# Pool-engine constant set-up and the Pool/DMA fold of the AdaLN modulation partial sums

A Trainium2 kernel in raw Bass, reviewed for correctness before it was run.

## The reference

~~~python
import jax, jax.numpy as jnp
from jax import lax
import numpy as np
D_MODEL = 1024
BATCH = 1
SEQ = 512
DEPTH = 1
EPS = 1e-6
N_SUB = 3
D_FF = 2816
CHUNK = 64
HG_HEADS = 4
HG_DK = 128
HG_DV = 128
HG_QK = HG_HEADS * HG_DK
HG_WIDTH = HG_HEADS * HG_DV
GLA_HEADS = 4
GLA_DK = 64
GLA_DV = 128
GLA_K = GLA_HEADS * GLA_DK
GLA_V = GLA_HEADS * GLA_DV
GLA_RANK = 16
GLA_NORMALIZER = 16.0
IN_SPLITS = (HG_QK, HG_QK, HG_WIDTH, HG_WIDTH,
             GLA_K, GLA_K, GLA_V, GLA_V, GLA_RANK,
             D_MODEL, D_MODEL)
IN_WIDTH = sum(IN_SPLITS)
IN_OFFSETS = tuple(int(o) for o in np.cumsum(IN_SPLITS)[:-1])
kernel_name = 'hybrid_hgrn2_gla_macaron_adaln'
def rms_norm(x, gain):
    xf = x.astype(jnp.float32)
    y = xf * lax.rsqrt(jnp.mean(xf * xf, axis=-1, keepdims=True) + EPS)
    return (y * gain.astype(jnp.float32)).astype(x.dtype)
def modulate(h, shift, scale):
    return h * (1 + scale[:, None, :]) + shift[:, None, :]
def swiglu(h, w_in, w_down):
    gate, up = jnp.split(h @ w_in, 2, axis=-1)
    return (jax.nn.silu(gate) * up) @ w_down
def to_heads(t, n_heads):
    b, s, w = t.shape
    return t.reshape(b, s, n_heads, w // n_heads).transpose(0, 2, 1, 3)
def from_heads(t):
    b, h, s, d = t.shape
    return t.transpose(0, 2, 1, 3).reshape(b, s, h * d)
def chunked_gated_linear_attention(q, k, v, log_a):
    b_, h_, t_, dk = q.shape
    dv = v.shape[-1]
    n = t_ // CHUNK
    def to_chunks(t):
        return jnp.moveaxis(t.astype(jnp.float32).reshape(b_, h_, n, CHUNK, t.shape[-1]), 2, 0)
    qc, kc, vc, gc = to_chunks(q), to_chunks(k), to_chunks(v), to_chunks(log_a)
    causal = jnp.tril(jnp.ones((CHUNK, CHUNK), dtype=bool))[:, :, None]
    def step(state, inp):
        qi, ki, vi, gi = inp
        b = jnp.cumsum(gi, axis=-2)
        o_inter = jnp.einsum('bhtk,bhkv->bhtv', qi * jnp.exp(b), state)
        diff = b[:, :, :, None, :] - b[:, :, None, :, :]
        decay = jnp.exp(jnp.where(causal, diff, -jnp.inf))
        scores = jnp.einsum('bhtk,bhsk,bhtsk->bhts', qi, ki, decay)
        o = o_inter + jnp.einsum('bhts,bhsv->bhtv', scores, vi)
        b_last = b[:, :, -1:, :]
        k_dec = ki * jnp.exp(b_last - b)
        state = (jnp.exp(b_last[:, :, 0, :])[..., None] * state
                 + jnp.einsum('bhsk,bhsv->bhkv', k_dec, vi))
        return state, o
    s0 = jnp.zeros((b_, h_, dk, dv), jnp.float32)
    _, o = lax.scan(step, s0, (qc, kc, vc, gc))
    return jnp.moveaxis(o, 0, 2).reshape(b_, h_, t_, dv)
def hgrn2_branch(q, f, i, g, lower_bound, norm_gain):
    dtype = i.dtype
    qf = jax.nn.silu(q.astype(jnp.float32))
    forget = lower_bound + (1 - lower_bound) * jax.nn.sigmoid(f.astype(jnp.float32))
    o = chunked_gated_linear_attention(to_heads(qf, HG_HEADS), to_heads(1 - forget, HG_HEADS),
                                       to_heads(i, HG_HEADS), to_heads(jnp.log(forget), HG_HEADS))
    o = rms_norm(o, norm_gain) * jax.nn.silu(to_heads(g, HG_HEADS).astype(jnp.float32))
    return from_heads(o).astype(dtype)
def gla_branch(q, k, v, g, gk_low, w_gk_up, b_gk_up, norm_gain):
    dtype = v.dtype
    gk = gk_low @ w_gk_up + b_gk_up
    log_a = jax.nn.log_sigmoid(gk.astype(jnp.float32)) / GLA_NORMALIZER
    qs = q.astype(jnp.float32) * (GLA_DK ** -0.5)
    o = chunked_gated_linear_attention(to_heads(qs, GLA_HEADS), to_heads(k, GLA_HEADS),
                                       to_heads(v, GLA_HEADS), to_heads(log_a, GLA_HEADS))
    o = rms_norm(o, norm_gain) * jax.nn.silu(to_heads(g, GLA_HEADS).astype(jnp.float32))
    return from_heads(o).astype(dtype)
def setup_inputs(seed: int = 0) -> dict:
    key = jax.random.key(seed)
    ks = jax.random.split(key, 20)
    D = D_MODEL
    def w(k, shape, fan_in, s=1.0):
        return jax.random.normal(k, shape, jnp.float32) * (s * fan_in ** -0.5)
    return {
        'x': jax.random.normal(ks[0], (BATCH, SEQ, D), jnp.float32),
        'c': jax.random.normal(ks[1], (BATCH, D), jnp.float32),
        'w_ada': w(ks[2], (DEPTH, D, N_SUB * 3 * D), D, 0.5),
        'b_ada': 0.02 * jax.random.normal(ks[3], (DEPTH, N_SUB * 3 * D), jnp.float32),
        'norm_gains': 1.0 + 0.02 * jax.random.normal(ks[4], (DEPTH, N_SUB, D), jnp.float32),
        'ffn1_w_in': w(ks[5], (DEPTH, D, 2 * D_FF), D),
        'ffn1_w_down': w(ks[6], (DEPTH, D_FF, D), D_FF),
        'w_in_mix': w(ks[7], (DEPTH, D, IN_WIDTH), D),
        'w_gk_up': w(ks[8], (DEPTH, GLA_RANK, GLA_K), GLA_RANK),
        'b_gk_up': 0.1 * jax.random.normal(ks[9], (DEPTH, GLA_K), jnp.float32),
        'lb_logits': 0.5 * jax.random.normal(ks[10], (DEPTH + 1, HG_QK), jnp.float32),
        'hg_norm': 1.0 + 0.02 * jax.random.normal(ks[11], (DEPTH, HG_DV), jnp.float32),
        'gla_norm': 1.0 + 0.02 * jax.random.normal(ks[12], (DEPTH, GLA_DV), jnp.float32),
        'w_up_hg': w(ks[13], (DEPTH, HG_WIDTH, D), HG_WIDTH),
        'w_up_gla': w(ks[14], (DEPTH, GLA_V, D), GLA_V),
        'w_out': w(ks[15], (DEPTH, D, D), D),
        'ffn2_w_in': w(ks[16], (DEPTH, D, 2 * D_FF), D),
        'ffn2_w_down': w(ks[17], (DEPTH, D_FF, D), D_FF),
        'final_norm': 1.0 + 0.02 * jax.random.normal(ks[18], (D,), jnp.float32),
    }
def reference(x, c, w_ada, b_ada, norm_gains, ffn1_w_in, ffn1_w_down, w_in_mix,
              w_gk_up, b_gk_up, lb_logits, hg_norm, gla_norm, w_up_hg, w_up_gla,
              w_out, ffn2_w_in, ffn2_w_down, final_norm):
    b_, _, d = x.shape
    lower_bounds = jnp.cumsum(jax.nn.softmax(lb_logits.astype(jnp.float32), axis=0), axis=0)
    cond = jax.nn.silu(c)
    for l in range(DEPTH):
        mod = (cond @ w_ada[l] + b_ada[l]).reshape(b_, N_SUB, 3, d)
        h = modulate(rms_norm(x, norm_gains[l, 0]), mod[:, 0, 0], mod[:, 0, 1])
        x = x + 0.5 * mod[:, 0, 2][:, None, :] * swiglu(h, ffn1_w_in[l], ffn1_w_down[l])
        h = modulate(rms_norm(x, norm_gains[l, 1]), mod[:, 1, 0], mod[:, 1, 1])
        proj = h @ w_in_mix[l]
        (hq, hf, hi, hg, gq, gk, gv, gg, g_low, r_hg, r_gla) = jnp.split(proj, IN_OFFSETS, axis=-1)
        y_hg = hgrn2_branch(hq, hf, hi, hg, lower_bounds[l], hg_norm[l])
        y_gla = gla_branch(gq, gk, gv, gg, g_low, w_gk_up[l], b_gk_up[l], gla_norm[l])
        merged = (jax.nn.sigmoid(r_hg) * (y_hg @ w_up_hg[l])
                  + jax.nn.sigmoid(r_gla) * (y_gla @ w_up_gla[l]))
        x = x + mod[:, 1, 2][:, None, :] * (merged @ w_out[l])
        h = modulate(rms_norm(x, norm_gains[l, 2]), mod[:, 2, 0], mod[:, 2, 1])
        x = x + 0.5 * mod[:, 2, 2][:, None, :] * swiglu(h, ffn2_w_in[l], ffn2_w_down[l])
    return rms_norm(x, final_norm)
_drawn_inputs = setup_inputs
def setup_inputs(seed=0):
    import zlib
    import numpy as np
    out = dict(_drawn_inputs(seed))
    spreads = {}
    factors = {'b_ada': 3.137,
     'norm_gains': 8.0,
     'b_gk_up': 8.0,
     'lb_logits': 8.0,
     'hg_norm': 8.0,
     'gla_norm': 8.0,
     'final_norm': 2.906}
    for name, (base, spread) in spreads.items():
        noise = np.random.default_rng([zlib.crc32(name.encode()), seed]).standard_normal(out[name].shape)
        drawn = base * np.exp(spread * noise) if base else spread * noise
        out[name] = __import__('jax').numpy.asarray(drawn.astype(out[name].dtype))
    for name, factor in factors.items():
        out[name] = (out[name] * factor).astype(out[name].dtype)
    return out
~~~

## The kernel before

This version failed with a data race:

~~~text
RaceCondition: Serialization hazard (Pool instruction with Q7 core 0 writing SBUF partitions 32-47 then Pool instruction with Q7 core 2 writing SBUF partitions 32-47): the earlier instruction is Pool instruction #12 and engine Pool is only synchronized with Pool instructions through #10 when the current instruction issues; two Q7 cores both reading, or both writing, the same 16 SBUF partitions at the same time can corrupt data and hang the Pool engine (seen on trn2 hardware). Make the Pool engine wait for the earlier instruction's completion before it issues the current one.
Earlier instruction:
I-381 :  PL Memset out=[dt.float32@GSEL_set+129:[[4, 32], [1, 1]]] mode=Const constant=1065353216  update:S[folded]++1
Current instruction:
I-384 :  PL TensorScalarAffineSelect out=[dt.float32@IDENT_set:[[128, 128], [1, 128]]] in=[R[Pool_val_1065353216_385], dt.float32@IDENT_set:[[128, 128], [1, 128]]] base=0 pattern=[[-1, 128]] channel_multiplier=1 compare_op=AluOpType.not_equal fill_value=nan  update:S[consts]++1
~~~

Parts that the change does not touch are left out, as marked.

~~~python
from contextlib import ExitStack
import concourse.bass as bass
from concourse import mybir
def trunk_program(nc, x, c, w_ada, b_ada, norm_gains, ffn1_w_in, ffn1_w_down, w_in_mix, w_gk_up, b_gk_up,
                  lb_logits, hg_norm, gla_norm, w_up_hg, w_up_gla, w_out, ffn2_w_in, ffn2_w_down,
                  final_norm, out):
    F32, F32R, BF16, I8 = mybir.dt.float32, mybir.dt.float32r, mybir.dt.bfloat16, mybir.dt.int8
    ACT, ALU = mybir.ActivationFunctionType, mybir.AluOpType
    ds = bass.ds
    P = 128
    T = x.shape[1]
    D = x.shape[2]
    DB = D // P
    TT = T // P
    FF = ffn1_w_down.shape[1]
    FB = FF // P
    CW = 256
    NP = FF // CW
    CHUNK = 64
    NC = T // CHUNK
    HEADS = 4
    EPS = 1e-6
    UNIT = DB * CW
    AW = 512
    LN_FLOOR = 2.0 ** -63
# ... lines 26 to 29 left out
    HQ, HF, HI, HG, GQ, GK, GV, GG, GLOW, RHG, RGLA = at
    N_F1IN = 0
    N_F1DOWN = N_F1IN + 2 * NP
    N_MIX = N_F1DOWN + 11
    MIX = [("hf", HF, 0), ("hq", HQ, 0), ("vh", HI, 0), ("gh", HG, 0), ("hf", HF, 1), ("hq", HQ, 1),
           ("vh", HI, 1), ("gh", HG, 1), ("low", GLOW, 0), ("gk", GK, 0), ("gq", GQ, 0), ("vg", GV, 0),
           ("gg", GG, 0), ("vg", GV, 1), ("gg", GG, 1)]
    N_END = N_MIX + len(MIX)
    N_OUT = N_END + 12
# ... lines 39 to 43 left out
    RANK = 16
    ctx = ExitStack()
    with ctx:
        def sb(name, shape, dt=F32):
            return ctx.enter_context(nc.sbuf_tensor(name, shape, dt))
        def sem(name):
            return ctx.enter_context(nc.semaphore(name))
        X = sb("X", [P, DB, T])
        RAW = [sb(f"RAW{s}", [P, UNIT]) for s in range(2)]
        WH = [sb(f"WH{s}", [P, UNIT], F32R) for s in range(2)]
        WL = [sb(f"WL{s}", [P, UNIT], F32R) for s in range(2)]
        S = sb("S", [P, T])
        PT = sb("PT", [P, 124])
        PST = sb("PST", [124, P])
        MOD = sb("MOD", [P, 9 * DB])
        AV = sb("AV", [P, 4, DB])
        GATE = sb("GATE", [P, 3, DB])
        COND = sb("COND", [P, DB])
        IDENT = sb("IDENT", [P, P])
        ONES = sb("ONES", [P, P])
        MASKF = sb("MASKF", [P, 64])
        MASK = sb("MASK", [P, 6, 64], I8)
        MASKD = sb("MASKD", [P, P], I8)
        RST = sb("RST", [P, T], BF16)
        R4 = sb("R4", [P, TT])
        SS = sb("SS", [P, TT])
        SHD = sb("SHD", [P, DB // 2])
        EPST = sb("EPST", [P, 1])
        LB = sb("LB", [P, HEADS])
        OML = sb("OML", [P, HEADS])
        LBD = sb("LBD", [P, HEADS])
        GT = sb("GT", [P, 2, NC])
        FT = sb("FT", [P, 2, NC])
        GKW = sb("GKW", [RANK, 256])
        GSEL = sb("GSEL", [P, 4])
        H_BYTES = DB * T * 4
        ARENA = 106496
# ... lines 81 to 84 left out
        HO = ARENA
        HH = place("HH", [P, DB, T], HO, F32R)
        HL = place("HL", [P, DB, T], HO + H_BYTES, F32R)
        OUTT = place("OUTT", [P, TT, D], HO)
        UH = place("UH", [P, FB, T], 0, F32R)
        UL = place("UL", [P, FB, T], FB * T * 4, F32R)
        NT = 2 * FB * T * 4 - 8192
        SG = place("SG", [P, 2, T], 2 * FB * T * 4)
        RMS = place("RMS", [P, T], 104448)
        TNH = place("TNH", [P, 4, T // 2], 94208)
        UF = place("UF", [P, FB, T], FB * T * 4)
        UF_FROM = 5
        TN3 = place("TN3", [P, DB, T], 4096)
        TS = place("TS", [P, 4, 4, T // 2], 53248)
        TH = place("TH", [P, 3, 4, T // 2], 2 * UF_FROM * T * 4, F32R)
        TL = place("TL", [P, 3, 4, T // 2], 2 * UF_FROM * T * 4 + 12288, F32R)
        SW = place("SW", [P, 4, 4 * P], 98304)
        P5 = place("P5", [P, 2, T // 2], 94208)
        LAST_K = (FB - 16, DB)
        LRAW = [place("LRAW0", [P, LAST_K[0], CW], HO + 2 * 2048), place("LRAW1", [P, LAST_K[1], CW], HO)]
        LWH = [place("LWH0", [P, LAST_K[0], CW], HO + 5 * 2048, F32R), place("LWH1", [P, LAST_K[1], CW], HO + 4 * 2048, F32R)]
        LWL = [place("LWL0", [P, LAST_K[0], CW], HO + H_BYTES + 5 * 2048, F32R),
               place("LWL1", [P, LAST_K[1], CW], HO + H_BYTES + 4 * 2048, F32R)]
        ADAW = [[place(f"ADAW{u}{s}", [P, 2, AW], o) for s, o in enumerate(at_)] for u, at_ in enumerate(
            ((94208, 98304, HO + H_BYTES, HO + H_BYTES + 4096), (32768, 36864, 40960, 45056)))]
        LATE_PIECE = 13
        YF = [place(f"YF{s}", [P, T], 94208 + 2048 * s) for s in range(2)]
        ACC = [place("ACC0", [P, AW], 102400), place("ACC1", [P, AW], HO + H_BYTES + 8192)]
        FOLD_IN = place("FOLD_IN", [P, 4, P], HO)
        FOLD = place("FOLD", [P, P], HO + 2048)
        ADA0 = place("ADA0", [P, 2, DB, 2, AW], 0)
        XST = place("XST", [P, TT, D], 65536)
        ACC_FIRST = [place("ACC_FIRSTa", [P, 2 * AW], NT), place("ACC_FIRSTb", [P, 2 * AW], 2 * FB * T * 4)]
        TN0 = place("TN0", [P, DB, T], HO + H_BYTES)
        RMS0 = place("RMS0", [P, T], HO + H_BYTES + (DB - 1) * T * 4)
        DIAG = place("DIAG", [P, TT, P], 104448)
        QHG = place("QHG", [P, HEADS, T], 0)
        KHG = place("KHG", [P, HEADS, T], 8192)
        CHG = place("CHG", [P, HEADS, T], 16384)
        VHG = place("VHG", [P, TT, 512], 24576)
        QGL = place("QGL", [P, 2, T], 32768)
        KGL = place("KGL", [P, 2, T], 36864)
        CGL = place("CGL", [P, 2, T], 40960)
        VGL = place("VGL", [P, TT, 512], 45056)
        GO = place("GO", [P, 2 * HEADS, T], 53248)
        KP = place("KP", [P, 6, T], 69632)
        SC = place("SC", [P, TT * 640], 81920)
        QP = place("QP", [P, 6, T // 2], 92160)
        QU = place("QU", [P, T], 98304)
        KL = place("KL", [P, T], 100352)
        W256 = place("W256", [P, T], 102400)
        W512 = place("W512", [P, T], 104448)
        YH = [place("YHh", [P, HEADS, T], 8192, F32R), place("YHg", [P, HEADS, T], 0, F32R)]
        YL = [place("YLh", [P, HEADS, T], 16384, F32R), place("YLg", [P, HEADS, T], 24576, F32R)]
        MH = place("MH", [P, DB, T], 53248, F32R)
        ML = place("ML", [P, DB, T], 69632, F32R)
        RG = [place(f"RG{s}", [P, 2, T], 86016 + 4096 * s) for s in range(2)]
        PS = ctx.enter_context(nc.psum_tensor("PS", [P, 8, 512], F32))
        PC_C, PC_BADA, PC_GAIN, PC_FINAL, PC_HGN, PC_GLN, PC_BGK, PC_LB = 0, 8, 80, 104, 112, 113, 114, 116
# ... lines 144 to 166 left out
        ada_red = sem("ada_red")
        fold_in, half_fold, folded = sem("fold_in"), sem("half_fold"), sem("folded")
        mod_ready = sem("mod_ready")
        xready = sem("xready")
        sq_ready, sacc = sem("sq_ready"), sem("sacc")
        ssq_done = sem("ssq_done")
        x_ln, x_rms = sem("x_ln"), sem("x_rms")
        av_ready, t_ready = sem("av_ready"), sem("t_ready")
        h_hi, h_lo = sem("h_hi"), sem("h_lo")
        silu_done, umul_done = sem("silu_done"), sem("umul_done")
        u_hi, u_lo = sem("u_hi"), sem("u_lo")
        mix_evac = sem("mix_evac")
        sc_clear = sem("sc_clear")
        gk_mm, gk_abs, gk_ln = sem("gk_mm"), sem("gk_abs"), sem("gk_ln")
        gk_sub = sem("gk_sub")
        logf, cum = sem("logf"), sem("cum")
        diffs, kl_diff = sem("diffs"), sem("kl_diff")
        gtab = sem("gtab")
        exps, prep = sem("exps"), sem("prep")
        score_done = sem("score_done")
        near_done, evac_v = sem("near_done"), sem("evac_v")
        evac_a = sem("evac_a")
        pv_done = sem("pv_done")
        sq_o, og_done = sem("sq_o"), sem("og_done")
        n_done, rs_ln, rs_ready = sem("n_done"), sem("rs_ln"), sem("rs_ready")
        yf_ready, y_hi, y_lo = sem("yf_ready"), sem("y_hi"), sem("y_lo")
        sig_done, merge = sem("sig_done"), sem("merge")
        m_hi, m_lo = sem("m_hi"), sem("m_lo")
        fin_y, fin_t, fin_ev = sem("fin_y"), sem("fin_t"), sem("fin_ev")
        fin_v, fin_a = sem("fin_v"), sem("fin_a")
        fin_ln, fin_r = sem("fin_ln"), sem("fin_r")
        out_dma = sem("out_dma")
        shift_diff, t_made = sem("shift_diff"), sem("t_made")
        tok_hi, tok_lo = sem("tok_hi"), sem("tok_lo")
        s_made, op_hi, op_lo = sem("s_made"), sem("op_hi"), sem("op_lo")
        prod, seed_b, p5_out, seed_c, c22 = sem("prod"), sem("seed_b"), sem("p5_out"), sem("seed_c"), sem("c22")
        down_half = sem("down_half")
        dve_self, act_self = sem("dve_self"), sem("act_self")
        LEVELS = [64, 32, 16, 8, 4, 2]
        def slot(n):
            return n % 2
        def raw_value(n):
            ups = sum(1 for q in range(4) if N_END + 3 * q + 2 <= n and slot(N_END + 3 * q + 2) == slot(n))
            return 16 * (n // 2 + 1 + ups)
        def blocks(ap, size):
            return ap.rearrange("p (n b) -> p n b", b=size)
        PREPS = [dict(q=QHG[:, h, :], k=KHG[:, h, :], c=CHG[:, h, :]) for h in range(HEADS)] + \
                [dict(q=QGL[:, g, :], k=KGL[:, g, :], c=CGL[:, g, :]) for g in range(2)]
        PREP_NEEDS = [2, 2, 6, 6, 11, 11]
        V_NEEDS = [3, 3, 7, 7, 12, 12, 14, 14]
        G_NEEDS = [4, 4, 8, 8, 13, 13, 15, 15]
        def prep_of(a):
            return a if a < HEADS else HEADS + (a - HEADS) // 2
        def rows_of(a):
            return slice(0, P) if a < HEADS else slice(64 * (a % 2), 64 * (a % 2) + 64)
        def before_prep(p):
            return {1: 0, 2: 1, 3: 2, 4: 3, 5: 5}[p]
        def norm_in(a):
            if a < HEADS:
                return CHG[:, a, :], KHG[:, a, :]
            return QHG[:, a - HEADS, :], VHG[:, a - HEADS, :]
        STAGES_AT = [(29, 30, 31, 32, 34, 39), (41, 43, 45, 46, 48, 51), (60, 61, 62, 63, 65, 70),
                     (78, 79, 81, 84, 86, 89), (97, 98, 99, 100, 103, 110), (104, 105, 106, 107, 113, 118),
                     (115, 116, 118, 119, 121, 125), (122, 123, 124, 126, 128, 131)]
        GK_AT = 80
        ORDER = ("E0 E1 a0 b0 E2 V0 A0 E3 a1 Q0 b1 T0 E4 U0 V1 A1 Q1 E5 T1 a2 U1 b2 E6 V2 A2 E7 Q2 a3 T2 b3 U2 E8 "
                 "V3 G0 G1 A3 E9 Q3 a4 T3 E10 b4 U3 V4 A4 E11 E12 Q4 V5 A5 a5 T4 b5 U4 Q5 E13 V6 T5 A6 U5 E14 Q6 "
                 "V7 T6 A7 U6 S0 Q7 T7 U7").split()
        X0_BANK = (0, 1, 2, 4, 5, 7, 4, 5)
        HT = T // 2
        SACC_LAST = (None, 9, 19)
        PE_TERMS = ((1,), ())
        TN0_BANK = (4, 5, 7, 2)
        def half_t(th):
            return slice(th * HT, (th + 1) * HT)
        TAIL_BANK = ((4, 5), (0, 1))
        FIN_BANK = ((2, 3), (6, 7))
        ROW = slice(HT, T)
        SEVEN_FROM = 2
        BASE = (N_F1IN, N_F2IN)
        SEVENS = 2 * (NP - SEVEN_FROM)
        T_MADE = ((1, 5, 6, 10), (11, 15, 19, 23))
        def first_at(which):
            return slot(BASE[which])
        def quarter_of(ap, kh, th):
            return ap[:, 4 * kh:4 * kh + 4, th * HT:(th + 1) * HT]
        def unit_of(which, i, half):
            return 2 * i + half + BASE[which]
        def seven(which, i, half):
            return 2 * i + half - 2 * SEVEN_FROM + SEVENS * which
        def raw_due(which, i, half):
            return 16 * i + raw_value(BASE[which] + half)
        def ada_buffer(piece, j):
            return ADAW[1 if piece >= LATE_PIECE else 0][j]
        def mix_banks(j):
            return (2, 3) if j % 2 == 0 else (0, 1)
        small, row = [], 0
        for src in (c.rearrange("a (n p) -> (a n) p", p=P), b_ada.rearrange("a (n p) -> (a n) p", p=P),
                    norm_gains[0].rearrange("g (n p) -> (g n) p", p=P), final_norm.rearrange("(n p) -> n p", p=P),
                    hg_norm, gla_norm, b_gk_up.rearrange("a (n p) -> (a n) p", p=P),
                    lb_logits.rearrange("a (n p) -> (a n) p", p=P)):
            small.append((PST[row:row + src.shape[0], :], src))
            row += src.shape[0]
        block = ctx.enter_context(nc.Block())
        @block.sync
        def _(sp):
            def load(n, nslot, dst_cols, src, wait=None):
                if wait is not None:
                    sp.wait_ge(unit_lo, wait)
                sp.dma_start(dst_cols, src).then_inc(raw_in[nslot], 16)
            def cols(w, col, kb0=0, nk=DB, width=CW):
                return w.rearrange("(k p) n -> p k n", p=P)[:, kb0:kb0 + nk, col] if not isinstance(col, int) \
                    else w.rearrange("(k p) n -> p k n", p=P)[:, kb0:kb0 + nk, col:col + width]
            def raw(n, nk=DB, width=CW):
                return RAW[slot(n)][:, 0:nk * width].rearrange("p (k c) -> p k c", c=width)
            for t in range(TT):
                sp.dma_start(XST[:, t, :], xv[t * P:(t + 1) * P, :]).then_inc(x_in, 16)
            ada_parts = ada.rearrange("(k p) (s n) -> p k s n", p=P, s=9)
            def load_ada0(half):
                for k in range(DB):
                    sp.dma_start(ADA0[:, half, k, :, :], ada_parts[:, k, 0:2, AW * half:AW * (half + 1)])\
                        .then_inc(ada0_in[DB * half + k], 16)
            w1 = ffn1_w_in[0]
            KH = DB // 2
            load_ada0(0)
            for n, col in ((0, 0), (1, FF)):
                sp.dma_start(raw(n)[:, 0:KH, :], cols(w1, col, 0, KH)).then_inc(low_in[n], 16)
            load_ada0(1)
            for n, col in ((0, 0), (1, FF)):
                sp.dma_start(raw(n)[:, KH:DB, :], cols(w1, col, KH, KH)).then_inc(raw_in[n], 16)
            def load_down(base_n, i, w):
                for q in range(2):
                    for piece, (kb0, nk) in enumerate(((0, 8), (8, 8), (16, FB - 16))):
                        n = base_n + 3 * q + piece
                        load(n, slot(n), raw(n, nk), cols(w, ds(2 * CW * i + q * CW, CW), kb0, nk), 6 * i + n - 1)
            def load_pair(i):
                load(2, 0, raw(2), cols(w1, ds(CW * i + CW, CW)), 2 * i + 1)
                load(3, 1, raw(3), cols(w1, ds(CW * i + CW + FF, CW)), 2 * i + 2)
            load_pair(0)
            with sp.Fori(1, NP - 1) as i:
                load_pair(i)
            for j in range(11):
                n = N_F1DOWN + j
                kb0, nk = ((0, 8), (8, 8), (16, FB - 16))[j % 3]
                load(n, slot(n), raw(n, nk), cols(ffn1_w_down[0], j // 3 * CW, kb0, nk), n - 1)
                if j == 6:
                    sp.wait_ge(unit_done, 2 * NP)
                    sp.dma_start(LRAW[0][:, :, :], cols(ffn1_w_down[0], 3 * CW, 16, FB - 16)).then_inc(last_in, 16)
            wm = w_in_mix[0]
            for j, (kind, col, half) in enumerate(MIX):
                n = N_MIX + j
                width = RANK if kind == "low" else CW
                load(n, slot(n), raw(n, DB, width), cols(wm, col + half * CW, width=width), n - 1)
            for pair in range(DB // 2):
                n = N_END + 3 * pair
                load(n, slot(n), raw(n), cols(wm, RHG + CW * pair), n - 1)
                load(n + 1, slot(n + 1), raw(n + 1), cols(wm, RGLA + CW * pair), n)
                up = raw(n + 2)
                sp.wait_ge(unit_lo, n + 1)
                sp.dma_start(up[:, 0:4, :], cols(w_up_hg[0], CW * pair, 0, 4)).then_inc(raw_in[slot(n)], 16)
                sp.dma_start(up[:, 4:8, :], cols(w_up_gla[0], CW * pair, 0, 4)).then_inc(raw_in[slot(n)], 16)
            for pair in range(3):
                n = N_OUT + pair
                load(n, slot(n), raw(n), cols(w_out[0], CW * pair), n - 1)
            sp.wait_ge(unit_done, N_END + 11)
            sp.dma_start(LRAW[1][:, :, :], cols(w_out[0], 3 * CW)).then_inc(last_in, 16)
            w2 = ffn2_w_in[0]
            with sp.Fori(0, NP) as i:
                load(N_F2IN, slot(N_F2IN), raw(N_F2IN), cols(w2, ds(CW * i, CW)), 2 * i + N_F2IN - 1)
                load(N_F2IN + 1, slot(N_F2IN + 1), raw(N_F2IN + 1), cols(w2, ds(CW * i + FF, CW)), 2 * i + N_F2IN)
            with sp.Fori(0, 2) as i:
                load_down(N_F2DOWN, i, ffn2_w_down[0])
            HEAD = 6 * P
            def store(t, cs):
                sp.dma_start(out[0, t * P:(t + 1) * P, cs], OUTT[:, t, cs]).then_inc(out_dma, 16)
            sp.wait_ge(fin_a, 2)
            store(0, slice(0, D))
            sp.wait_ge(fin_v, 2)
            store(1, slice(0, D))
            sp.wait_ge(fin_a, 3)
            store(2, slice(0, HEAD))
            sp.wait_ge(fin_v, 3)
            store(3, slice(0, HEAD))
            sp.wait_ge(fin_a, 4)
            store(2, slice(HEAD, D))
            sp.wait_ge(fin_v, 4)
            store(3, slice(HEAD, D))
            sp.wait_ge(out_dma, 16 * 6)
        @block.gpsimd
        def _(pool):
            for counted in (silu_done, umul_done, u_lo, sig_done, merge, m_lo, ssq_done, x_ln, x_rms):
                pool.sem_inc(counted, 1)
            pool.sem_inc(sacc, DB + 1)
            pool.sem_inc(sq_ready, DB)
            pool.sem_inc(t_ready, DB)
            cn = [0]
            def done(ins):
                cn[0] += 1
                ins.then_inc(consts, 1)
            done(nc.gpsimd.memset(ONES[:, :], 1.0))
            done(nc.gpsimd.memset(IDENT[:, :], 0.0))
            done(nc.gpsimd.memset(EPST[:, :], EPS))
            done(nc.gpsimd.memset(GT[:, :, :], 0.0))
            done(nc.gpsimd.memset(RST[:, :], 1.0))
            nc.gpsimd.memset(GSEL[:, :], 0.0).then_inc(folded, 1)
            pool.wait_ge(consts, cn[0])
            pool.wait_ge(folded, 1)
            for g in range(4):
                nc.gpsimd.memset(GSEL[32 * g:32 * g + 32, g:g + 1], 1.0).then_inc(folded, 1)
            done(nc.gpsimd.affine_select(out=IDENT[:, :], in_=IDENT[:, :], compare_op=ALU.not_equal, fill=1.0,
                                         base=0, pattern=[[-1, P]], channel_multiplier=1))
            pool.wait_ge(consts, cn[0])
            done(nc.gpsimd.tensor_copy(MASKD[:, :], IDENT[:, :]))
            done(nc.gpsimd.memset(blocks(RST[:, :], CHUNK)[:, :, 0], 0.0))
            for l, B in enumerate(LEVELS):
                h, nb = B // 2, P // B
                done(nc.gpsimd.memset(MASKF[:, :], 1.0))
                pool.wait_ge(consts, cn[0])
                m = MASKF[:, :].rearrange("p (n h) -> p n h", h=h)
                done(nc.gpsimd.affine_select(out=m, in_=m, compare_op=ALU.is_ge, fill=0.0, base=0,
                                             pattern=[[-B, nb], [0, h]], channel_multiplier=1))
                pool.wait_ge(consts, cn[0])
                done(nc.gpsimd.affine_select(out=m, in_=m, compare_op=ALU.is_ge, fill=0.0, base=h - 1,
                                             pattern=[[B, nb], [0, h]], channel_multiplier=-1))
                pool.wait_ge(consts, cn[0])
                done(nc.gpsimd.tensor_copy(MASK[:, l, :], MASKF[:, :]))
                pool.wait_ge(consts, cn[0])
            ada_rows = ada.rearrange("(k p) n -> p k n", p=P)
            def load_ada(piece):
                for j in range(4):
                    if piece not in (4, LATE_PIECE):
                        pool.wait_ge(ada_acc, DB * (piece - 1) + 2 * j + 2)
                    pool.dma_start(ada_buffer(piece, j)[:, :, :], ada_rows[:, 2 * j:2 * j + 2, piece * AW:(piece + 1) * AW])\
                        .then_inc(ada_in[j], 16)
            pool.wait_ge(unit_done, 2 * NP)
            pool.wait_ge(u_lo, 1 + NP)
            def fold_rows(piece):
                pool.wait_ge(ada_acc, DB * (piece + 1))
                if piece > 4:
                    pool.wait_ge(folded, piece)
                for g in range(4):
                    pool.dma_start(FOLD_IN[32 * g:32 * g + 32, :, :].rearrange("r q m -> r (q m)"),
                                   ACC[piece % 2][:, g * P:(g + 1) * P]).then_inc(fold_in, 16)
                pool.wait_ge(fold_in, 64 * (piece - 3))
                nc.gpsimd.tensor_tensor(FOLD_IN[:, 0:2, :], FOLD_IN[:, 0:2, :], FOLD_IN[:, 2:4, :], ALU.add).then_inc(half_fold, 1)
                pool.wait_ge(half_fold, piece - 3)
                if piece > 4:
                    pool.wait_ge(ada_red, piece)
                nc.gpsimd.tensor_tensor(FOLD[:, :], FOLD_IN[:, 0, :], FOLD_IN[:, 1, :], ALU.add).then_inc(folded, 1)
            load_ada(4)
            for piece in range(4, LATE_PIECE):
                if piece + 1 < LATE_PIECE:
                    load_ada(piece + 1)
                fold_rows(piece)
            pool.wait_ge(h_lo, 3 * DB)
            nc.gpsimd.memset(SC[:, :], 0.0).then_inc(sc_clear, 1)
            nc.gpsimd.memset(KP[:, :, :], 0.0).then_inc(sc_clear, 1)
            pool.wait_ge(sc_clear, 2)
            for p in range(6):
                cc = PREPS[p]["c"]
                pool.wait_ge(cum, p + 1)
                if p:
                    pool.wait_ge(score_done, 6 * before_prep(p) + 3)
                for l, B in enumerate(LEVELS):
                    h = B // 2
                    cb = blocks(cc, B)
                    mid = cb[:, :, h - 1:h].to_broadcast([P, T // B, h])
                    nc.gpsimd.tensor_tensor(QP[:, l, :].rearrange("p (n h) -> p n h", h=h), cb[:, :, h:B], mid,
                                            ALU.subtract).then_inc(diffs, 1)
                for l, B in enumerate(LEVELS):
                    h = B // 2
                    cb = blocks(cc, B)
                    mid = cb[:, :, h - 1:h].to_broadcast([P, T // B, h])
                    nc.gpsimd.tensor_tensor(blocks(KP[:, l, :], B)[:, :, 0:h], mid, cb[:, :, 0:h],
                                            ALU.subtract).then_inc(diffs, 1)
            pool.wait_ge(y_lo, 2 * HEADS)
            for piece in range(LATE_PIECE, NP + 7):
                load_ada(piece)
        @block.tensor
        def _(pe):
            mm = nc.tensor.matmul
            def weights(n, width=CW):
                hi = WH[slot(n)][:, :].rearrange("p (k c) -> p k c", c=width)
                lo = WL[slot(n)][:, :].rearrange("p (k c) -> p k c", c=width)
                return hi, lo
            def three(ps, whi, wlo, ahi, alo, start, stop):
                mm(ps, whi, ahi, start=start, stop=False)
                mm(ps, whi, alo, start=False, stop=False)
                return mm(ps, wlo, ahi, start=False, stop=stop)
            def unit(n, value, banks, ahi, alo, kb0=0, nk=DB, first=True, last=True, wait_h=None,
                     width=CW, before=None):
                pe.wait_ge(unit_lo, value)
                whi, wlo = weights(n, width)
                for k in range(nk):
                    if before is not None:
                        before(k)
                    if wait_h is not None:
                        pe.wait_ge(h_lo, wait_h + k + 1)
                    for m in range(max(width // P, 1)):
                        w = slice(m * P, min((m + 1) * P, width))
                        rows = w.stop - w.start
                        ins = three(PS[0:rows, banks[m], :], whi[:, k, w], wlo[:, k, w], ahi[:, kb0 + k, :],
                                    alo[:, kb0 + k, :], first and k == 0, last and k == nk - 1)
                ins.then_inc(unit_done, 1)
            def unit_x(n, value, banks, ahi, alo, kb0=0, nk=DB, first=True, before=None):
                pe.wait_ge(unit_lo, value)
                whi, wlo = weights(n)
                for m in range(2):
                    for k in range(nk):
                        if m == 1 and before is not None:
                            before(k + 3)
                        w = slice(m * P, (m + 1) * P)
                        ins = three(PS[:, banks[m], :], whi[:, k, w], wlo[:, k, w], ahi[:, kb0 + k, :],
                                    alo[:, kb0 + k, :], first and k == 0, k == nk - 1)
                    ins.then_inc(unit_half if m == 0 else unit_done, 1)
            def unit_v(n, banks, before):
                pe.wait_ge(unit_lo, n + 1)
                whi, wlo = weights(n)
                for t in range(TT):
                    ps = PS[:, banks[t // 2], (t % 2) * CW:(t % 2 + 1) * CW]
                    tok = slice(t * P, (t + 1) * P)
                    for k in range(DB):
                        if k % 4 == 0:
                            before(2 * t + k // 4)
                        mm(ps, HH[:, k, tok], whi[:, k, :], start=k == 0, stop=False)
                        mm(ps, HL[:, k, tok], whi[:, k, :], start=False, stop=False)
                        ins = mm(ps, HH[:, k, tok], wlo[:, k, :], start=False, stop=k == DB - 1)
                ins.then_inc(unit_done, 1)
            def last_unit(e, ahi, alo, kb0, first, sum_at):
                pe.wait_ge(last_lo, e + 1)
                nk = LAST_K[e]
                for th in range(2):
                    for m in range(2):
                        w = slice(m * P, (m + 1) * P)
                        for k in range(nk):
                            if (th, m, k) == sum_at:
                                half_sum(e + 1, 0)
                            ins = three(PS[:, 2 + 2 * th + m, half_t(th)], LWH[e][:, k, w], LWL[e][:, k, w],
                                        ahi[:, kb0 + k, half_t(th)], alo[:, kb0 + k, half_t(th)], first and k == 0, k == nk - 1)
                        if (th, m) == (1, 1):
                            ins.then_inc(last_done, 1)
                        else:
                            ins.then_inc(quarter, 1)
            def half_sum(g, th):
                ps = PS[:, 7 - th, half_t(th)]
                if th == 0:
                    pe.wait_ge(sacc, SACC_LAST[g] + 8)
                    mm(ps, ONES[:, :], S[:, half_t(th)], start=True, stop=False)
                    pe.wait_ge(sq_ready, 8 + 10 * (g - 1) + 8)
                    mm(ps, ONES[:, :], SG[:, 1, half_t(th)], start=False, stop=True).then_inc(ssq_done, 1)
                else:
                    pe.wait_ge(sacc, SACC_LAST[g] + 10)
                    pe.wait_ge(mod_ready, LATE_PIECE if g == 1 else NP + 7)
                    mm(ps, ONES[:, :], S[:, half_t(th)], start=True, stop=True).then_inc(ssq_done, 1)
            def first_units(n0, banks, g):
                for th in range(2):
                    for u in range(2):
                        n = n0 + u
                        pe.wait_ge(unit_lo, n + 1)
                        whi, wlo = weights(n)
                        for k in range(DB):
                            if th == 0 and u == 0 and k == 4:
                                half_sum(g, 1)
                            pe.wait_ge(h_lo, DB + 2 * DB * (g - 1) + DB * th + k + 1)
                            for m in range(2):
                                w = slice(m * P, (m + 1) * P)
                                ins = three(PS[:, banks[u][m], half_t(th)], whi[:, k, w], wlo[:, k, w],
                                            HH[:, k, half_t(th)], HL[:, k, half_t(th)], k == 0, k == DB - 1)
                        if th:
                            ins.then_inc(unit_done, 1)
            def sum_squares(g):
                pe.wait_ge(sacc, 9 * g + 9)
                mm(PS[:, 7, :], ONES[:, :], S[:, :], start=True, stop=True).then_inc(ssq_done, 1)
            pe.wait_ge(consts, 6)
            pe.wait_ge(small_in, 16 * 8)
            nc.tensor.transpose(PS[:, 5, 0:124], PST[:, :], IDENT[0:124, 0:124]).then_inc(small_t, 1)
            pe.wait_ge(x_in, 16 * TT)
            def transpose_x(b):
                for t in range(TT):
                    ins = nc.tensor.transpose(PS[:, X0_BANK[b], t * P:(t + 1) * P], XST[:, t, b * P:(b + 1) * P],
                                              IDENT[:, :])
                ins.then_inc(xt_done, 1)
            def normalised(b):
                for t in range(TT):
                    ins = mm(PS[:, TN0_BANK[b], t * P:(t + 1) * P], XST[:, t, b * P:(b + 1) * P], DIAG[:, t, :],
                             start=True, stop=True)
                ins.then_inc(tn_done, 1)
            def ada0_columns(half):
                return [(s, m, DB * s + 4 * half + m) for s in range(2) for m in range(4)]
            def ada0_reduce(half):
                pe.wait_ge(ada_acc, 16 * half + 16)
                for s, m, col in ada0_columns(half):
                    whole = not PE_TERMS[half]
                    ins = mm(PS[:, 6, col:col + 1], ACC_FIRST[half][:, AW * s + m * P:AW * s + (m + 1) * P],
                             ONES[:, 0:1], start=whole, stop=whole or (s, m) == (1, 3))
                ins.then_inc(ada_red, 2)
            for b in (0, 1, 2):
                transpose_x(b)
            pe.wait_ge(cond_ready, 1)
            for k in PE_TERMS[0]:
                pe.wait_ge(ada0_in[k], 16)
                for j, (s, m, col) in enumerate(ada0_columns(0)):
                    mm(PS[:, 6, col:col + 1], ADA0[:, 0, k, s, m * P:(m + 1) * P], COND[:, k:k + 1],
                       start=k == PE_TERMS[0][0] and j == 0, stop=False)
            pe.wait_ge(small_ready, 1)
            pe.wait_ge(dg_ready, TT)
            for b in (0, 1):
                normalised(b)
            ada0_reduce(0)
            pe.wait_ge(xready, 3)
# ... lines 577 to 581 left out
            def ada_reduce(piece):
                pe.wait_ge(mod_ready, piece)
                if piece < LATE_PIECE:
                    pe.wait_ge(folded, 5 + piece - 3)
                    mm(PS[:, 6, 0:4], FOLD[:, :], GSEL[:, :], start=True, stop=True).then_inc(ada_red, 1)
                    return
# ... lines 588 to 925 left out
        def _(act):
            A = nc.scalar.activation
# ... lines 928 to 1369 left out
        def _(dve):
            V = nc.vector
# ... lines 1372 to 1967 left out
_INS = ["x", "c", "w_ada", "b_ada", "norm_gains", "ffn1_w_in", "ffn1_w_down", "w_in_mix", "w_gk_up", "b_gk_up",
        "lb_logits", "hg_norm", "gla_norm", "w_up_hg", "w_up_gla", "w_out", "ffn2_w_in", "ffn2_w_down", "final_norm"]
def kernel(**inputs):
# ... lines 1971 to 1976 left out
    for name in _INS:
        a = _np.ascontiguousarray(inputs[name])
        arrays[f"in_{name}_dram"] = a
        args.append(nc.dram_tensor(f"in_{name}_dram", a.shape, _mybir.dt.from_np(a.dtype), kind="ExternalInput").ap())
    args.append(nc.dram_tensor("out_0_dram", inputs["x"].shape, _mybir.dt.float32, kind="ExternalOutput").ap())
# ... lines 1982 to 1985 left out
~~~

## The change

The AdaLN modulation columns are accumulated per partition into `ACC` and must be summed over 128 partitions. Pool reshapes each accumulator by DMA into `FOLD_IN`, adds the four sub-blocks into `FOLD`, and lets PE finish all four column groups with one small matmul against the selector `GSEL`. The change orders the construction of `GSEL`: each 32-partition memset waits for the one before it, and Pool waits for the last before it goes on to `IDENT`. This is meant to keep two Q7 cores from writing the same partitions at once.

~~~diff
--- before.py
+++ after.py
@@ -369,11 +369,12 @@
             done(nc.gpsimd.memset(GT[:, :, :], 0.0))
             done(nc.gpsimd.memset(RST[:, :], 1.0))
             nc.gpsimd.memset(GSEL[:, :], 0.0).then_inc(folded, 1)
             pool.wait_ge(consts, cn[0])
-            pool.wait_ge(folded, 1)
             for g in range(4):
+                pool.wait_ge(folded, g + 1)
                 nc.gpsimd.memset(GSEL[32 * g:32 * g + 32, g:g + 1], 1.0).then_inc(folded, 1)
+            pool.wait_ge(folded, 5)
             done(nc.gpsimd.affine_select(out=IDENT[:, :], in_=IDENT[:, :], compare_op=ALU.not_equal, fill=1.0,
                                          base=0, pattern=[[-1, P]], channel_multiplier=1))
             pool.wait_ge(consts, cn[0])
             done(nc.gpsimd.tensor_copy(MASKD[:, :], IDENT[:, :]))
~~~

## The check

The check is the build for the chip, then a run in the instruction-level simulator with its race detector on. The run must end, and the outputs must be finite and agree with the reference within bounds. The ways it can end:

A. it passes
B. a data race: two accesses to the same memory (SBUF, PSUM or DRAM) that nothing orders, a PSUM bank conflict among them
C. a semaphore race: a wait that different increments can meet, or an increment or clear that is not ordered with a wait and can change what the wait sees
D. deadlock or hang: instructions wait on each other for ever, whether the build finds the cycle, the simulator stops, or the run times out
E. NaN or inf turns up in an output or on the way
F. wrong values: finite, but they differ from the reference by more than the check allows
G. a read of memory that was never written or still holds another tile's data, or an access out of bounds
H. the build refuses the kernel: no space, an operand or instruction that the hardware rules do not allow, or a check of the builder such as low-precision accumulation
I. the chip stops the program with an error

## The review, before the run

**The reported hazard.** The memset on `GSEL[32*g:32*g+32, ...]` starts at a shifted partition, so core 0 can serve partitions 32-47 while a full-height instruction gives them to core 2. The GPSIMD reference of the Trainium skill says that consecutive Pool instructions do not synchronise the cores.

- Before the loop, `pool.wait_ge(consts, cn[0])` covers the five full-height memsets.
- `pool.wait_ge(folded, g + 1)` at g=0 covers the zeroing of `GSEL`. At g=1, 2, 3 it covers the previous band.
- `pool.wait_ge(folded, 5)` covers band 3 before the `affine_select` on `IDENT`.

The zero memset leaves `folded` at 1 and the bands leave it at 2, 3, 4, 5. Every wait is reachable and only Pool increments are visible, so this part is closed. `consts` still reaches 6 at the `affine_select`, which matches `pe.wait_ge(consts, 6)`. The later Pool constants are full height, and their dependent steps have waits.

**Fold arithmetic.** The DMA sends ACC row p=4r+q to `FOLD_IN[32g+r, q, :]`. Two adds sum over q, and `GSEL` sums over the 32 rows of band g. `PS[m, g]` is therefore the full column sum. Safe. The DMA sides differ in shape (32×512 against 128×128) but hold 16384 elements each, and the earlier version built with them.

**`fold_in`, `half_fold`, `ada_red`.** Four DMAs of 16 give 64 per piece, matching `64 * (piece - 3)`. `half_fold` reaches piece-3. `ada_red` starts at 4 after the two `ada0_reduce` calls, so `ada_red >= piece` means that PE has read the previous `FOLD`. All three are correct.

**`folded` in `fold_rows`: least trusted.** The base is 5, so fold 4 leaves 6, fold 5 leaves 7, and fold p leaves p+2. PE's `pe.wait_ge(folded, 5 + piece - 3)` is p+2 and correct.

Pool's reuse guard is `pool.wait_ge(folded, piece)`, but the previous fold leaves p+1. At piece 5 the guard asks for 5, which the memsets alone satisfy. At piece 6 it asks for 6, which is fold 4 and not fold 5. It is one short on every trip and would need `piece + 1`.

The guard protects `FOLD_IN`. The second `tensor_tensor` of fold p-1 reads `FOLD_IN[:, 0, :]` and `FOLD_IN[:, 1, :]`, and the next piece's four DMAs overwrite them. Pool issues both, but program order does not mean that the add has completed. The code itself waits on `half_fold` between two adds for this reason. `ada_red >= piece` would prove the earlier add complete, but it comes after the DMAs.

The only other candidate is `pool.wait_ge(ada_acc, DB * (piece + 1))`. It orders the two only if the accumulation of piece p finishes after PE has reduced piece p-1. `ACC[piece % 2]` is double buffered, which suggests that accumulation may run one piece ahead. The accumulation code is not shown, so a hidden wait could still close this.

**`FOLD_IN`/`FOLD` against HH.** They occupy the first 2560 bytes of HH. `unit_done >= 2*NP` covers the previous readers, and `LRAW0` starts at HO+4096, clear of them. The next writer of `HH[:, 1, :]` must follow PE's read for piece 12. PE first waits for `mod_ready` 13 in the second `half_sum`, and some first-half h tiles are consumed before that. This is a second, weaker suspicion.

**Deadlock.** `load_ada(piece+1)` needs only the accumulation of `piece`, and fold p needs PE only for reduce p-1. No cycle is visible.

**Numerics and uninitialised reads.** The sums stay in fp32 with a changed order. `GSEL` is zeroed before its ones are set, and PE reads it only after `folded` reaches 6.

Chances: A 29%, B 57%, C 2%, D 4%, E 1%, F 4%, G 1%, H 1%, I 1%.

Forecast: B

## The result

The version failed with a data race.

~~~text
RaceCondition: Single-core race (core 0)
WRITE(FOLD_IN_82) without proper synchronization with prior op READ(FOLD_IN_82) which is Pool instruction #56, but this WRITE is only synchronized with Pool instructions through #55. The current op is SDMA packets on SWDGE queue 0 (qPoolDynamic) engines 0,1,2,3,4,5,6,7,8,9,10,11,12,13,14,15 (#16 on engine 0).
Prior Instruction I-464 :  PL TensorTensor wait:S[half_fold]>=1 out=[dt.float32@FOLD_83_set:[[128, 128], [1, 128]]] in=[dt.float32@FOLD_IN_82_set:[[512, 128], [1, 128]], dt.float32@FOLD_IN_82_set+128:[[512, 128], [1, 128]]] op=AluOpType.add  update:S[folded]++1
Current Instruction I-475 :  PL DMACopy wait:S[folded]>=5 out=[dt.float32@FOLD_IN_82_set:[[512, 32], [128, 4], [1, 128]]] in=[dt.float32@ACC1_81_set:[[512, 128], [1, 1], [1, 128]]] queue=qPoolDynamic mode=Copy oob_is_err=True cce_op=AluOpType.bypass single_packet=False ant_dge_precooked=False  update:S[fold_in]+=16
~~~

## The repair

A later version passed the same check. Against the failing version:

~~~diff
--- before.py
+++ after.py
@@ -398,19 +398,19 @@
                     if piece not in (4, LATE_PIECE):
                         pool.wait_ge(ada_acc, DB * (piece - 1) + 2 * j + 2)
                     pool.dma_start(ada_buffer(piece, j)[:, :, :], ada_rows[:, 2 * j:2 * j + 2, piece * AW:(piece + 1) * AW])\
                         .then_inc(ada_in[j], 16)
             pool.wait_ge(unit_done, 2 * NP)
             pool.wait_ge(u_lo, 1 + NP)
             def fold_rows(piece):
                 pool.wait_ge(ada_acc, DB * (piece + 1))
                 if piece > 4:
-                    pool.wait_ge(folded, piece)
+                    pool.wait_ge(folded, piece + 1)
                 for g in range(4):
                     pool.dma_start(FOLD_IN[32 * g:32 * g + 32, :, :].rearrange("r q m -> r (q m)"),
                                    ACC[piece % 2][:, g * P:(g + 1) * P]).then_inc(fold_in, 16)
                 pool.wait_ge(fold_in, 64 * (piece - 3))
                 nc.gpsimd.tensor_tensor(FOLD_IN[:, 0:2, :], FOLD_IN[:, 0:2, :], FOLD_IN[:, 2:4, :], ALU.add).then_inc(half_fold, 1)
                 pool.wait_ge(half_fold, piece - 3)
                 if piece > 4:
                     pool.wait_ge(ada_red, piece)
                 nc.gpsimd.tensor_tensor(FOLD[:, :], FOLD_IN[:, 0, :], FOLD_IN[:, 1, :], ALU.add).then_inc(folded, 1)
~~~

## Why

The faulty line is the reuse guard in `fold_rows`, `pool.wait_ge(folded, piece)`, which asks for one increment too few. The diff does not touch it.

Count `folded`. The zero memset of `GSEL` raises it to 1, and the four band memsets raise it to 2, 3, 4 and 5. After that, the printed code raises it only at the second add of each `fold_rows` call. Fold 4 therefore leaves 6, fold 5 leaves 7, and fold p leaves p + 2. PE uses the same base in `pe.wait_ge(folded, 5 + piece - 3)`.

Before fold p writes `FOLD_IN`, the second add of fold p - 1 must have finished reading it. That add raises `folded` to p + 1. The guard asks only for p, a value reached without that add. At piece 5 it asks for 5, which the `GSEL` memsets already supply. Pool has even waited for that value, at `pool.wait_ge(folded, 5)`, so the guard adds nothing there.

The tool's message fits this trip exactly.

- The prior instruction waits `S[half_fold]>=1`. Since the code waits for `piece - 3`, this is the second add of piece 4. It reads the first two sub-blocks of `FOLD_IN` and updates `folded`.
- The current instruction waits `S[folded]>=5` and reads `ACC1`, so it is piece 5. Neither operand has an offset, so it is the g=0 copy.
- The copy is synchronised with Pool instructions only through #55, and the unfinished reader is #56. The copy may therefore write bytes that the add has not yet read.

The same code has a wait on `half_fold` between its two adds for this reason: program order on Pool does not prove completion. `pool.wait_ge(ada_red, piece)` would prove it, because PE reduces `FOLD` only after the add, but it stands after the four copies. The wait `pool.wait_ge(ada_acc, DB * (piece + 1))` comes before the copies. The run shows that it does not carry the ordering. The increments of `ada_acc` are among the left-out lines.

The reviewed diff cures the hazard between Q7 cores that was reported before it. The failing version gets past that point and stops at the next fault. The guard is identical in the earlier listing, and `folded` already stood at 5 there after the memsets, so the fault predates the diff.

The repair is one line: `pool.wait_ge(folded, piece + 1)`. Piece 5 now waits for 6, which only fold 4's second add supplies, and piece 12 waits for 13, supplied by fold 11. It is a real ordering on the completion of the right instruction, so it cures the race and does not merely silence the check. It cannot deadlock, because the awaited increment comes from an earlier Pool instruction whose own waits do not depend on it. Nothing else differs between the failing and the passing version, so the `GSEL` waits have no part in this cure.

The race detector stopped at the first conflict. The count says that pieces 6 to 12 had the same shortfall, but no run reported them. Whether the values would have come out wrong in the failing version is not shown.

## On a chip

The Trainium skill, in "GPSIMD Engine Reference", says that a Pool instruction's completion holds back only what waits on its semaphore; if the copy's data lands before the add has read, the earlier piece's sums mix two pieces. No chip run is shown. "DMA: Bandwidth & Descriptors" gives about 1 µs to the first byte of a DMA issued from GpSimd, so the add may often finish first and the harm may be rare.

## The review in hindsight

The review forecast B and named the cause. The deciding step was to count `folded` from its new base rather than trust the guard's form: "the previous fold leaves p+1. At piece 5 the guard asks for 5, which the memsets alone satisfy." It also identified the reader (the second add), the writers (the next piece's DMAs) and the fix, `piece + 1`, which is the repair as made.

It rightly checked the other waits that could have closed the gap. It dismissed `ada_red` because that wait stands after the DMAs, and it left `ada_acc` open because the accumulation code is left out. That open question is consistent with the 29% kept for a pass.

Its second suspicion, `HH` overwriting `FOLD` before PE's read for piece 12, did not materialise: the repaired version passed with that code unchanged. The review had marked it as weaker, so this is no real flaw.

## What to carry to other kernels

When one semaphore counts several kinds of event, write down its value after each event and check every waiter against that table; here PE's wait used the base of 5 and Pool's reuse guard was one short. Ask of each reuse guard which instruction supplies the last increment it needs: if an earlier set-up instruction can meet it, it does not order the reuse. Where a compute instruction and a later DMA issued from the same engine touch the same bytes and one of them writes, something must order the DMA behind the instruction's completion; issue order alone does not. The race detector here reported one conflict and stopped, so after curing such a conflict, recheck the other waits on the same semaphore.
